# A change to a kernel

A Trainium2 kernel in raw Bass. Each change is traced through the code before it is run; then its result is given, and at the end why.

## The inputs

From the reference program:

~~~python
D_MODEL = 1024
BATCH = 1
SEQ = 1024
DEPTH = 2
N_MIXERS = 2
N_LAYERS_A = (DEPTH + 1) // 2
N_LAYERS_B = DEPTH // 2
CHUNK = 64
EPS = 1e-6
GDN_HEADS = 8
GDN_DK = 128
GDN_DV = 128
GDN_CONV = 4
GDN_QK = GDN_HEADS * GDN_DK
GDN_V = GDN_HEADS * GDN_DV
GDN_QKV = 2 * GDN_QK + GDN_V
GDN_IN = 2 * GDN_QK + 2 * GDN_V + 2 * GDN_HEADS
GLA_HEADS = 4
GLA_DK = D_MODEL // 2 // GLA_HEADS
GLA_DV = D_MODEL // GLA_HEADS
GLA_GATE_RANK = 16
GLA_TAU = 16.0
GLA_K = GLA_HEADS * GLA_DK
GLA_V = GLA_HEADS * GLA_DV
GLA_IN = 2 * GLA_K + 2 * GLA_V + GLA_GATE_RANK
D_FF = 2816
FFN_CONV = 3
kernel_name = "hybrid_gdn_gla_convglu_sandwich"
_drawn_inputs = setup_inputs
def setup_inputs(seed: int = 0) -> dict:
    key = jax.random.key(seed)
    ks = jax.random.split(key, 20)
    f32 = jnp.float32
    nrm = lambda k, shape, scale: jax.random.normal(k, shape, f32) * scale
    gain = lambda k, shape: 1.0 + 0.05 * jax.random.normal(k, shape, f32)
    dt = jnp.exp(jax.random.uniform(ks[4], (N_LAYERS_A, GDN_HEADS), f32,
                                    np.log(1e-3), np.log(1e-1)))
    return {
        "x": jax.random.normal(ks[0], (BATCH, SEQ, D_MODEL), f32),
        "gdn_w_in": nrm(ks[1], (N_LAYERS_A, D_MODEL, GDN_IN), D_MODEL ** -0.5),
        "gdn_conv_w": nrm(ks[2], (N_LAYERS_A, GDN_CONV, GDN_QKV), GDN_CONV ** -0.5),
        "gdn_a_log": jnp.log(jax.random.uniform(ks[3], (N_LAYERS_A, GDN_HEADS), f32, 1.0, 16.0)),
        "gdn_dt_bias": dt + jnp.log(-jnp.expm1(-dt)),
        "gdn_o_norm": gain(ks[5], (N_LAYERS_A, GDN_DV)),
        "gdn_w_out": nrm(ks[6], (N_LAYERS_A, GDN_V, D_MODEL), GDN_V ** -0.5),
        "gla_w_in": nrm(ks[7], (N_LAYERS_B, D_MODEL, GLA_IN), D_MODEL ** -0.5),
        "gla_w_gate_up": nrm(ks[8], (N_LAYERS_B, GLA_GATE_RANK, GLA_K), GLA_GATE_RANK ** -0.5),
        "gla_gate_bias": nrm(ks[9], (N_LAYERS_B, GLA_K), 0.1),
        "gla_o_norm": gain(ks[10], (N_LAYERS_B, GLA_DV)),
        "gla_w_out": nrm(ks[11], (N_LAYERS_B, GLA_V, D_MODEL), GLA_V ** -0.5),
        "mix_pre_norm": gain(ks[12], (DEPTH, D_MODEL)),
        "mix_post_norm": gain(ks[13], (DEPTH, D_MODEL)),
        "ffn_pre_norm": gain(ks[14], (DEPTH, D_MODEL)),
        "ffn_post_norm": gain(ks[15], (DEPTH, D_MODEL)),
        "ffn_w_up": nrm(ks[16], (DEPTH, D_MODEL, 2 * D_FF), D_MODEL ** -0.5),
        "ffn_conv_w": nrm(ks[17], (DEPTH, FFN_CONV, 2 * D_FF), FFN_CONV ** -0.5),
        "ffn_w_down": nrm(ks[18], (DEPTH, D_FF, D_MODEL), D_FF ** -0.5),
    }
def setup_inputs(seed=0):
    import zlib
    import numpy as np
    out = dict(_drawn_inputs(seed))
    spreads = {}
    factors = {}
    for name, (base, spread) in spreads.items():
        noise = np.random.default_rng([zlib.crc32(name.encode()), seed]).standard_normal(out[name].shape)
        drawn = base * np.exp(spread * noise) if base else spread * noise
        out[name] = __import__('jax').numpy.asarray(drawn.astype(out[name].dtype))
    for name, factor in factors.items():
        out[name] = (out[name] * factor).astype(out[name].dtype)
    return out
~~~

## The kernel

This version passes the check below. Parts that the changes do not touch are left out, as marked.

~~~python
# ... lines 1 to 3 stand in the diff
P = 128
T = 1024
D = 1024
KT = D // P
NT = T // P
HALF = 512
EPS = 1e-6
F32 = mybir.dt.float32
F32R = mybir.dt.float32r
# ... lines 13 to 16 left out
FT = D_FF // P
UP_TILES = 2 * FT
PAIR = 2
# ... lines 20 to 28 stand in the diff
def semaphores(nc, ctx, tag):
    made = []
    def sem(name):
        made.append(ctx.enter_context(nc.semaphore(tag + name)))
        return made[-1]
# ... lines 34 to 40 left out
def product3(pe, out, w_hi, w_lo, x_hi, x_lo, first, last):
    pe.matmul(out, w_hi, x_hi, start=first, stop=False)
    pe.matmul(out, w_hi, x_lo, start=False, stop=False)
    return pe.matmul(out, w_lo, x_hi, start=False, stop=last)
def ffn(nc, ctx, layer, w_up, conv_w, w_down, x_hi, x_lo, acc):
    sb, ps = buffers(nc, ctx)
    n_ = f"f{layer}_"
    sem = semaphores(nc, ctx, n_)
    raw = [sb(f"{n_}raw{i}", [P, D]) for i in range(RING)]
    w_hi = [sb(f"{n_}whi{i}", [P, D], F32R) for i in range(RING)]
    w_lo = [sb(f"{n_}wlo{i}", [P, D], F32R) for i in range(RING)]
# ... lines 52 to 63 left out
    s_conv = sem("conv_done")
# ... lines 65 to 69 left out
    s_free = sem("down_bank_free")
    def slot(c):
        return c % RING
    def turn(g, c):
        return 2 * g + c // RING
# ... lines 75 to 158 left out
        for half in range(2):
# ... lines 160 to 209 left out
        rows = slice(b // 2 * P, (b // 2 + 1) * P)
# ... lines 211 to 249 left out
def token_pass(nc, tag, consts, x_in, x_out, post_gain, pre_gain, x_hi, x_lo, acc=None, lead=None,
               mixed=None, w_out=None):
    ident, eps = consts["ident"], consts["eps"]
    ctx = ExitStack()
    with ctx:
        sb, ps = buffers(nc, ctx)
        n_ = tag + "_"
        sem = semaphores(nc, ctx, n_)
        def ring(name, shape, dt=F32, n=2):
            return [sb(f"{n_}{name}{i}", shape, dt) for i in range(n)]
        xt, xn, xs = (ring(x, [P, D]) for x in ("xt", "xn", "xs"))
        ss, std, rms = (ring(x, [P, 2]) for x in ("ss", "std", "rms"))
        post = sb(n_ + "post", [P, D])
        pre = sb(n_ + "pre", [P, D])
        turned = lead["turned"] if lead else [ps(f"{n_}turned{i}", [P, KT, P]) for i in range(2)]
        s_gain = sem("gains_loaded")
        s_xin = [sem(f"x_arrived{i}") for i in range(2)]
        s_xout = [sem(f"x_stored{i}") for i in range(2)]
        s_mstd = sem("m_deviation")
        s_post = sem("m_normed")
        s_xn = sem("x_updated")
        s_xstd = sem("x_deviation")
        s_xs = sem("x_normed")
        s_turn = sem("x_turned")
        s_xhi = sem("x_high")
        s_free = sem("turned_free")
# ... lines 276 to 287 left out
            s_ohi, s_olo = sem("mixed_high"), sem("mixed_low")
            s_m = sem("m_product_done")
# ... lines 290 to 294 left out
        def m_of(c, s):
            if w_out is not None:
                return m_ps[s][:, :]
            return acc[:, bass.ds(c, 1), :].rearrange("p a d -> p (a d)")
# ... lines 299 to 320 left out
            def load_x(c, s):
                sp.dma_start(xt[s][:, :], x_in[bass.ds(c, 1), :, :].rearrange("a p d -> p (a d)")) \
                    .then_inc(s_xin[s], 16)
# ... lines 324 to 326 left out
            def store(c, s):
                if x_out is not None:
                    sp.wait_ge(s_xn, c + 1)
                    sp.dma_start(x_out[bass.ds(c, 1), :, :].rearrange("a p d -> p (a d)"), xn[s][:, :]) \
                        .then_inc(s_xout[s], 16)
                else:
                    sp.wait_ge(s_xs, c + 1)
# ... lines 334 to 368 left out
            def m_deviation(i, s):
                if w_out is not None:
                    act.wait_ge(s_m, i * 2 + s + 1)
                if lead:
                    act.wait_ge(lead["added"], lead["added_before"] + 2 * (i * 2 + s + 1))
                if not first(i):
                    act.wait_ge(s_post, i * 2 + s - 1)
                act.activation(squares[:, :], m_of(i * 2 + s, s), ACT.Square, accum_out=ss[s][:, 0:1])
                act.drain()
                act.activation(std[s][:, 0:1], ss[s][:, 0:1], ACT.Sqrt, scale=1.0 / D,
                               bias=eps[:, 0:1]).then_inc(s_mstd, 1)
            def x_deviation(i, s):
                if post_gain is not None:
                    act.wait_ge(s_xn, i * 2 + s)
                else:
                    act.wait_ge(s_xin[1 - s], 16 * (i + s))
                act.activation(squares[:, :], updated[1 - s][:, :], ACT.Square, accum_out=ss[1 - s][:, 1:2])
                act.drain()
                act.activation(std[1 - s][:, 1:2], ss[1 - s][:, 1:2], ACT.Sqrt, scale=1.0 / D,
                               bias=eps[:, 0:1]).then_inc(s_xstd, 1)
# ... lines 389 to 488 left out
            def product(s, half, kt):
                cols = slice(half * HALF, (half + 1) * HALF)
                return product3(pe, m_ps[s][:, cols], o_hi[s][:, kt, :], o_lo[s][:, kt, :], w_hi[:, kt, cols],
                                w_lo[:, kt, cols], kt == 0, kt == KT - 1)
# ... lines 493 to 516 left out
    sb, _ = buffers(nc, ctx)
    ident = sb("ident", [P, P])
    upper = sb("upper", [P, P])
    ones = sb("ones", [P, P])
    eps = sb("eps", [P, 1])
# ... lines 522 to 546 left out
    return dict(ident=ident, upper=upper, ones=ones, eps=eps, masks=masks, ident_made=ident_made,
                masks_made=masks_made)
def first_pass(nc, consts, x_in, pre_gain, x_hi, x_lo):
    ident, eps = consts["ident"], consts["eps"]
    ctx = ExitStack()
    with ctx:
        sb, ps = buffers(nc, ctx)
        sem = semaphores(nc, ctx, "first_")
        RINGS = 4
        xt = [sb(f"first_xt{c}", [P, D]) for c in range(NT)]
        xs = [sb(f"first_xs{c}", [P, D]) for c in range(RINGS)]
        squares = sb("first_squares", [P, D])
        pre = sb("first_pre", [P, D])
        ss, std, rms = (sb(f"first_{x}", [P, NT]) for x in ("ss", "std", "rms"))
        turned = [ps(f"first_turned{i}", [P, KT, P]) for i in range(RINGS)]
        s_made = sem("identity_made")
        s_gain = sem("gain_loaded")
        s_x = [sem(f"x_arrived{c}") for c in range(NT)]
        s_std, s_xs = sem("x_deviation"), sem("x_normed")
        s_turn, s_hi, s_lo = sem("x_turned"), sem("x_high"), sem("x_low")
# ... lines 567 to 634 left out
B = 16
BLOCK8 = 136
JOINS = (4, 5, 6)
SLOTS = 2
def token_logits(pe, out, x_hi, x_lo, w_hi, w_lo):
    for half in range(2):
        t = slice(half * HALF, (half + 1) * HALF)
        for kt in range(KT):
            last = product3(pe, out[:, t], w_hi[:, kt, :], w_lo[:, kt, :], x_hi[:, kt, t], x_lo[:, kt, t],
                            kt == 0, kt == KT - 1)
    return last
def wide(column, n=P):
# ... lines 647 to 657 stand in the diff
        w_hi = [sb(f"g_whi{i}", [P, D], F32R) for i in range(SLOTS)]
        w_lo = [sb(f"g_wlo{i}", [P, D], F32R) for i in range(SLOTS)]
        pad = GDN_TAPS - 1
        u = [sb(f"g_u{i}", [P, pad + T]) for i in range(2)]
        taps = sb("g_taps", [P, 3 * H, GDN_TAPS])
        qT, kT, vT = (sb(f"g_{x}T", [P, T]) for x in "qkv")
        def chunks(name):
            return sb("g_" + name, [P, NT, P])
        kt = chunks("kt")
        kn = chunks("kn")
        kb = chunks("kb")
        vb = chunks("vb")
        decay = chunks("decay")
        from_start = chunks("fromstart")
        aT = chunks("aT")
        first = chunks("first")
        firstT = chunks("firstT")
        inv = chunks("inv")
        invT = chunks("invT")
        cT = chunks("cT")
        m1 = chunks("m1")
        attn = m1
        columns = sb("g_columns", [P, T])
        cumT = sb("g_cumT", [H * NT, P])
        wTn = chunks("wTn")
        qdT = chunks("qdT")
        on = chunks("on")
        zc = sb("g_zc", [P, T])
# ... lines 686 to 694 left out
        g_y, g_abs, g_den, g_log = (sb(f"g_gate{x}", [P, H, NT]) for x in ("y", "abs", "den", "log"))
        logitsT = m1[0:2 * H, :, :].rearrange("p c t -> p (c t)")
        chunk_decay = sb("g_cd", [P, NT])
        gain = sb("g_gain", [P, 1])
        ssk, stdk, rsk, ssq, stdq, rq = (sb(f"g_{x}", [P, NT]) for x in ("ssk", "stdk", "rsk", "ssq", "stdq", "rq"))
        factor = sb("g_factor", [P, NT])
# ... lines 701 to 706 stand in the diff
        lane_a = sb("g_lanea", [P, 2 * BLOCK8])
        lane_x = sb("g_lanex", [P, 2 * BLOCK8])
# ... lines 709 to 712 left out
        pa = ps("g_pa", [P, T])
        pm = ps("g_pm", [P, T])
        pt = ps("g_pt", [P, 2 * T])
# ... lines 716 to 721 left out
        def by_chunk(x, at=0):
# ... lines 723 to 732 left out
        s_a = sem("projection_half_done")
        s_u = sem("projection_half_evicted")
        s_conv, s_silu = sem("conv_done"), sem("conv_activated")
# ... lines 736 to 738 left out
        s_dm, s_dx = sem("decay_exponent_made"), sem("decay_exps_made")
# ... lines 740 to 745 left out
        s_ct, s_m1p, s_m1 = sem("coupling_made"), sem("coupling_product_done"), sem("coupling_product_copied")
        s_x, s_t = sem("join_products_done"), sem("blocks_joined")
        s_g, s_ap = sem("query_key_products_done"), sem("query_key_products_decayed")
        s_vtok, s_vb = sem("values_by_token_in_psum"), sem("values_scaled")
        s_kb, s_kn = sem("keys_decayed_from_start"), sem("keys_decayed_to_end")
        s_qd = sem("queries_decayed")
        s_w, s_wn = sem("w_product_done"), sem("w_copied")
        s_vnp, s_vn = sem("new_value_done"), sem("new_value_copied")
        s_kdp, s_state = sem("chunk_output_done"), sem("state_updated")
        s_oc, s_sqo = sem("output_copied"), sem("output_squares_made")
# ... lines 756 to 761 stand in the diff
            return isinstance(h, int) and h == H - 1
        def slot(k):
# ... lines 764 to 766 left out
        def halves(h, k, half):
            return 2 * (4 * h + k + 1) + half + 1
        block = ctx.enter_context(nc.Block())
        def heads(engine, body, after):
            body(0)
            with engine.Fori(1, H - 1) as h:
                body(h)
            body(H - 1)
            after(H)
        @block.sync
        def _(sp):
# ... lines 778 to 782 left out
            def store(h):
                sp.wait_ge(s_og, h + 1)
                sp.dma_start(mixed[bass.ds(h, 1), :, :].rearrange("a p t -> p (a t)"), zc[:, :]) \
                    .then_inc(s_ost, 16)
# ... lines 787 to 792 left out
            def load_columns(h):
                if not peeled(h):
                    sp.wait_ge(s_dx, 2 * h)
                sp.dma_start(columns[:, :], cum_rows[bass.ds(h, 1), :].partition_broadcast(P)).then_inc(s_col, 16)
            sp.wait_ge(s_cumT, 1)
            sp.dma_start(cum_rows.rearrange("h (c t) -> (h c) t", c=NT), cumT[:, :]).then_inc(s_rows, 16)
            sp.wait_ge(s_rows, 16)
            load_columns(0)
            def body(h):
                for k in (1, 2) if final(h) else (1, 2, 3, 4):
                    sp.wait_ge(s_lo, begun(h, k - SLOTS))
                    load(h, k)
                    if k == 1 and not final(h):
# ... lines 806 to 813 stand in the diff
                pool.memset(u[i][:, 0:pad], 0.0)
            pool.memset(lane_x[:, :], 0.0)
            pool.drain()
# ... lines 817 to 823 left out
            def coupling(h, n):
                if n:
                    pool.wait_ge(s_m1p, 2 * J * h + 2 * n)
# ... lines 827 to 846 left out
            def body(h):
# ... lines 848 to 856 left out
                coupling(h, 2)
                if not peeled(h):
                    pool.wait_ge(s_kdp, 8 * h)
# ... lines 860 to 869 stand in the diff
                s = slot(k)
                act.wait_ge(s_raw[s], 16 * (2 * h + (k + 1) // 2) + 16)
                if not (peeled(h) and k < 1):
                    act.wait_ge(s_a, halves(h, k - SLOTS, 1))
                act.activation(w_hi[s][:, :], raw[s][:, :], ACT.Copy).then_inc(s_hi, 1)
            def evict(h, k, half):
                cols = slice(half * HALF, (half + 1) * HALF)
                if k == 0 and not peeled(h):
                    act.wait_ge(s_g, h)
                act.wait_ge(s_a, halves(h, k, half))
                if k == 3 or (final(h) and k == 2):
                    if half == 0 and not peeled(h):
                        act.wait_ge(s_ost, 16 * h)
# ... lines 883 to 893 left out
            def decay_exps(h):
# ... lines 895 to 897 left out
                if not peeled(h):
                    act.wait_ge(s_qd, h)
                act.activation(from_start[:, :, :], by_chunk(columns), ACT.Exp).then_inc(s_dx, 1)
            def key_squares(h):
                act.wait_ge(s_ktok, h + 1)
                if not peeled(h):
                    act.wait_ge(s_ct, J * h)
                act.activation(aT[:, :, :], by_chunk(pm), ACT.Square).then_inc(s_ksq, 1)
                if not peeled(h):
                    act.wait_ge(s_kb, h)
                act.activation(kt[:, :, :], by_chunk(pm), ACT.Copy).then_inc(s_kc, 1)
# ... lines 909 to 916 stand in the diff
                              3: lambda: (evict(h, 0, 1), high(h, 2)),
                              5: lambda: evict(h, 1, 0),
                              6: lambda: silu(qT, 3 * h + 2)}
                for n in range(NT):
                    if scans:
                        act.wait_ge(s_vnp, 8 * (h - 1) + n + 1)
                        act.activation(vn[n % 2][:, :], pt[:, T:T + P], ACT.Copy).then_inc(s_vn, 1)
                    if n in beside:
                        beside[n]()
                if projects:
                    act.wait_ge(s_qtok, h + 1)
                    act.activation(wTn[:, :, :], by_chunk(pm), ACT.Square).then_inc(s_qsq, 1)
# ... lines 929 to 931 left out
            def output_copy(h):
                act.wait_ge(s_kdp, 8 * h + 8)
                act.activation(on[:, :, :], by_chunk(pt), ACT.Copy).then_inc(s_oc, 1)
                act.drain()
            def output_squares(h):
                act.activation(inv[:, :, :], on[:, :, :], ACT.Square).then_inc(s_sqo, 1)
            def output_deviation(h):
                act.wait_ge(s_sso, h + 1)
                act.activation(stdo[:, :], sso[:, :], ACT.Sqrt, scale=1.0 / P, bias=eps[:, 0:1]) \
                    .then_inc(s_stdo, 1)
            def output_norm(h):
                act.wait_ge(s_rso, h + 1)
                for c in range(NT):
                    ins = act.activation(on[:, c, :], on[:, c, :], ACT.Copy, scale=rso[:, c:c + 1])
                ins.then_inc(s_on, 1)
# ... lines 947 to 960 left out
            def prepare(h):
# ... lines 962 to 967 left out
                act.activation(stdq[:, :], ssq[:, :], ACT.Sqrt, bias=eps[:, 0:1]).then_inc(s_qstd, 1)
                if not peeled(h):
                    output_deviation(h - 1)
                    output_norm(h - 1)
# ... lines 972 to 982 stand in the diff
                act.wait_ge(s_w, h + 1)
                act.activation(wTn[:, :, :], by_chunk(pm), ACT.Copy, scale=-1.0).then_inc(s_wn, 1)
                if not final(h):
# ... lines 986 to 1003 left out
            act.activation(gate_hi[:, :, :], gate_raw[:, :, :], ACT.Copy).then_inc(s_gwhi, 1)
# ... lines 1005 to 1009 left out
            silu(kT, 1)
            decay_exps(0)
            key_squares(0)
            key_deviation(0)
# ... lines 1014 to 1021 stand in the diff
                w = taps[:, bass.ds(tap_row, 1), :]
                for n in some:
                    tap = pad - n
                    dve.drain()
                    if n == some[0]:
                        dve.wait_ge(s_u, landed)
# ... lines 1028 to 1165 left out
            def output_sums(h):
                dve.wait_ge(s_sqo, h + 1)
                dve.tensor_reduce(out=sso[:, :], in_=inv[:, :, :], axis=AX_X, op=ALU.add)
                dve.drain()
                dve.tensor_tensor(sso[:, :], sso[:, :], rq[:, :], ALU.mult)
                dve.drain()
                dve.tensor_tensor(sso[:, :], sso[:, :], rq[:, :], ALU.mult).then_inc(s_sso, 1)
            def output_norm(h):
                dve.wait_ge(s_stdo, h + 1)
                dve.reciprocal(rso[:, :], stdo[:, :])
                dve.drain()
                dve.tensor_tensor(rso[:, :], rso[:, :], rq[:, :], ALU.mult).then_inc(s_rso, 1)
            def output_gate(h):
                dve.wait_ge(s_oT, h + 1)
                dve.scalar_tensor_tensor(out=zc[:, :], in0=pm[:, :], scalar=gain[:, 0:1], in1=zc[:, :],
                                         op0=ALU.mult, op1=ALU.mult).then_inc(s_og, 1)
# ... lines 1182 to 1228 left out
            def make_gates():
# ... lines 1230 to 1255 left out
                dve.tensor_copy(g_y[:, :, :], cum_ps.rearrange("p (h c) -> p h c", h=H)).then_inc(s_cum, 1)
                dve.drain()
                dve.tensor_tensor(g_abs[:, :, :], total_ps.rearrange("p (h c) -> p h c", h=H),
                                  gates[:, :, G_CUM, :], ALU.subtract).then_inc(s_gr, 1)
# ... lines 1260 to 1265 left out
            conv(kT, u[0], 1, halves(0, -1, 1), range(GDN_TAPS))
            key_chain(0)
# ... lines 1268 to 1275 stand in the diff
                for n in some:
                    if final(h) and n >= 24:
                        return
                    k, half, part = n // 8, n // 4 % 2, n % 4
                    s = slot(k)
                    cols = slice(half * HALF, (half + 1) * HALF)
                    if part == 0:
                        pe.wait_ge(s_lo, begun(h, k))
                        if not (peeled(h) and n < 0):
                            pe.wait_ge(s_u, halves(h, k, half) - 2)
# ... lines 1286 to 1313 left out
            def turn(source):
                for c in range(NT):
                    last = pe.transpose(by_chunk(pm)[:, c, :], source[:, c, :], ident[:, :])
                return last
# ... lines 1318 to 1449 left out
            def scan(h):
                for c in range(NT):
                    scan_value(h - 1, c)
                    fill(h, 2 * c)
                    scan_output(h - 1, c)
                    if c == NT - 1:
                        queries_by_token(h)
                    fill(h, 2 * c + 1)
            def body(h):
                if peeled(h):
                    first_scan()
                else:
# ... lines 1462 to 1471 stand in the diff
GLA_DV = 256
GLA_RANK = 16
GLA_TILES = 6
GLA_TAU = 16.0
def gla(nc, consts, w_in, w_small, w_up, bias, o_gain, x_hi, x_lo, mixed):
    ident, eps, masks = consts["ident"], consts["eps"], consts["masks"]
# ... lines 1478 to 1481 left out
    ctx = ExitStack()
    with ctx:
        sb, ps = buffers(nc, ctx)
        sem = semaphores(nc, ctx, "l_")
        H = GLA_HEADS
        raw = [sb(f"l_raw{i}", [P, D]) for i in range(SLOTS)]
        w_hi = [sb(f"l_whi{i}", [P, D], F32R) for i in range(SLOTS)]
        w_lo = [sb(f"l_wlo{i}", [P, D], F32R) for i in range(SLOTS)]
# ... lines 1490 to 1496 left out
        keep = sb("l_keep", [P, NT, P])
        qT, kT, bh, attn, tmp, qd, kd = (sb("l_" + x, [P, T]) for x in ("qT", "kT", "bh", "attn", "tmp", "qd", "kd"))
        vT, r, rc, og, ex = ([sb(f"l_{x}{i}", [P, T]) for i in range(2)] for x in ("vT", "r", "rc", "og", "ex"))
        y, absolute = ex
        kt = sb("l_kt", [P, NT, P])
        v = sb("l_v", [P, NT, GLA_DV])
        on = sb("l_on", [P, NT, GLA_DV])
# ... lines 1504 to 1506 left out
        gain = sb("l_gain", [P, 2])
        pa = ps("l_pa", [P, T])
        pm = ps("l_pm", [P, T])
        pt = ps("l_pt", [P, 2 * T])
# ... lines 1511 to 1516 left out
        s_lraw, s_lhi, s_llo = sem("gate_w_raw"), sem("gate_w_high"), sem("gate_w_low")
# ... lines 1518 to 1521 left out
        s_a, s_u = sem("projection_half_done"), sem("projection_half_evicted")
# ... lines 1523 to 1530 left out
        s_kdp, s_o, s_state = sem("state_product_done"), sem("chunk_output_done"), sem("state_updated")
        s_sqo, s_sso, s_stdo = sem("output_squares_made"), sem("output_squares_summed"), sem("output_deviation")
        s_on, s_oT, s_og, s_ost = sem("output_normed"), sem("output_turned"), sem("output_gated"), sem("output_stored")
# ... lines 1534 to 1536 left out
        def heads(engine, body, after):
            body(0)
            with engine.Fori(1, H) as h:
                body(h)
            after(H)
# ... lines 1542 to 1546 left out
            def store(h):
                for j in range(2):
                    sp.wait_ge(s_og, 2 * h + j + 1)
                    sp.dma_start(mixed[bass.ds(2 * h + j, 1), :, :].rearrange("a p t -> p (a t)"), og[j][:, :]) \
                        .then_inc(s_ost, 16)
# ... lines 1552 to 1606 left out
            def output_squares(h):
                act.wait_ge(s_o, 8 * h + 8)
                act.activation(on[:, :, :], pt[:, :].rearrange("p (c d) -> p c d", c=NT), ACT.Square) \
                    .then_inc(s_sqo, 1)
            def output_deviation(h):
                act.wait_ge(s_sso, h + 1)
                act.activation(stdo[:, :], sso[:, :], ACT.Sqrt, scale=1.0 / GLA_DV, bias=eps[:, 0:1]) \
                    .then_inc(s_stdo, 1)
# ... lines 1615 to 1714 left out
            def output_sums(h):
                dve.wait_ge(s_sqo, h + 1)
                dve.tensor_reduce(out=sso[:, :], in_=on[:, :, :], axis=AX_X, op=ALU.add).then_inc(s_sso, 1)
            def output_norm(h):
                dve.wait_ge(s_stdo, h + 1)
                dve.reciprocal(rso[:, :], stdo[:, :])
                dve.drain()
                dve.tensor_tensor(on[:, :, :], pt[:, :].rearrange("p (c d) -> p c d", c=NT),
                                  wide(rso[:, :], GLA_DV), ALU.mult).then_inc(s_on, 1)
            def output_gate(h):
                dve.wait_ge(s_rc, h + 1)
                if not (isinstance(h, int) and h == 0):
                    dve.wait_ge(s_ost, 32 * h)
                dve.wait_ge(s_oT, h + 1)
                for j in range(2):
                    dve.scalar_tensor_tensor(out=og[j][:, :], in0=pt[:, j * T:(j + 1) * T], scalar=gain[:, j:j + 1],
                                             in1=rc[j][:, :], op0=ALU.mult, op1=ALU.mult).then_inc(s_og, 1)
# ... lines 1732 to 1788 left out
            def after(h):
                for c in range(NT - 1):
                    update_state(h - 1, c)
                output_sums(h - 1)
                output_norm(h - 1)
                output_gate(h - 1)
            heads(dve, body, after)
        @block.tensor
        def _(pe):
# ... lines 1798 to 1831 left out
            def turn(out, source):
                for c in range(NT):
                    last = pe.transpose(out[:, c, :], source[:, c, :], ident[:, :])
                return last
# ... lines 1836 to 1897 left out
            def body(h):
                project(h)
                prepare(h)
            def after(h):
                for n in range(NT):
                    scan_chunk(h - 1, n)
                output_turn(h - 1)
            pe.wait_ge(s_llo, 1)
            token_logits(pe, lowT_ps, x_hi, x_lo, low_hi, low_lo).then_inc(s_lowTp, 1)
            heads(pe, body, after)
def build_program(nc, x, gdn_w_in, gdn_w_gates, gdn_conv_w, gdn_a_log, gdn_dt_bias, gdn_o_gain, gdn_w_out,
                  gla_w_in, gla_w_low, gla_w_up, gla_bias, gla_o_gain, gla_w_out, mix_pre, mix_post, ffn_pre,
                  ffn_post, ffn_w_up, ffn_conv_w, ffn_w_down, out):
    x_mid = [nc.dram_tensor(f"x_mid{i}", (NT, P, D), F32, kind="Internal").ap() for i in range(3)]
    mixed = nc.dram_tensor("mixed", (KT, P, T), F32, kind="Internal").ap()
# ... lines 1913 to 1921 stand in the diff
                    lead = ffn(nc, stack, layer, ffn_w_up, ffn_conv_w, ffn_w_down, x_hi, x_lo, acc)
# ... lines 1923 to 1932 stand in the diff
                   mixed=mixed, w_out=gla_w_out)
        feed_forward(1, x_mid[2], out, None)
def kernel(**inputs):
    import numpy as np
    import concourse.bacc as bacc
# ... lines 1938 to 1960 left out
        "gdn_w_in": gdn_tiles,
# ... lines 1962 to 1989 left out
~~~

## The check

Each version is built for the chip and then run in the instruction-level simulator with its race detector on. The run must end, and the outputs must be finite and agree with the reference within bounds. A version can fail by a data race, a semaphore race, a deadlock, NaN or inf, wrong values, a read of memory that it has not written, or a refusal by the build. The simulator fills memory that was never written with NaN and refuses most reads of bytes that still belong to an earlier tile.

## Change 1, to the kernel above

~~~diff
--- before.py
+++ after.py
@@ -1,3 +1,4 @@
+import math
 from contextlib import ExitStack
 import concourse.bass as bass
 from concourse import mybir
@@ -20,9 +21,12 @@
 GROUPS = FT // PAIR
 FFN_TAPS = 3
 RING = 3
-def buffers(nc, ctx):
+def buffers(nc, ctx, home=None):
     def sb(name, shape, dt=F32):
-        return ctx.enter_context(nc.sbuf_tensor(name, shape, dt))
+        made = ctx.enter_context(nc.sbuf_tensor(name, shape, dt))
+        if home is not None:
+            home[made.name] = nc.sbuf_base - 4 * math.prod(shape[1:])
+        return made
     def ps(name, shape, dt=F32):
         return ctx.enter_context(nc.psum_tensor(name, shape, dt))
     return sb, ps
@@ -647,11 +651,227 @@
     return column.unsqueeze(2).to_broadcast([P, column.shape[1], n])
 def each(mask, n=NT):
     return mask.unsqueeze(1).to_broadcast([mask.shape[0], n, mask.shape[1]])
-def gdn(nc, consts, w_in, w_gates, conv_w, a_log, dt_bias, o_gain, x_hi, x_lo, mixed, cum_rows):
+def placed(nc, name, shape, dtype, offset):
+    return nc.alloc_sbuf_tensor_at(name, shape, dtype, offset=offset)
+def flat(x):
+    return x[:, :, :].rearrange("p c t -> p (c t)")
+def mixer_tail(nc, sem, eps, ident, w_out, mixed, x_in, x_out, post_gain, pre_gain, x_hi, x_lo, x_raw, early, w_hi, w_lo, w_raw,
+               acc, rows, scratch, part_ps, late_ps, turned):
+    E = len(acc)
+    ss, std, rms = scratch
+    xt, xn, xs = (rows[2 * n:2 * n + 2] for n in range(3))
+    post, pre = rows[6:8]
+    s_wraw = [sem(f"out_w_raw{n}") for n in range(KT)]
+    s_whi, s_wlo = sem("out_w_high"), sem("out_w_low")
+    s_oraw = [sem(f"mixed_arrived{n}") for n in range(NT)]
+    s_ohi, s_olo = sem("mixed_high"), sem("mixed_low")
+    s_part, s_kept = sem("early_part_done"), sem("early_part_kept")
+    s_lhi, s_llo = sem("last_mixed_high"), sem("last_mixed_low")
+    s_m, s_add = sem("m_product_done"), sem("m_parts_added")
+    s_gain = sem("gains_loaded")
+    s_xin, s_xout = ([sem(f"{x}{n}") for n in range(2)] for x in ("x_arrived", "x_stored"))
+    s_mstd, s_post, s_xn = sem("m_deviation"), sem("m_normed"), sem("x_updated")
+    s_xstd, s_xs, s_turn, s_xhi, s_free = (sem(x) for x in ("x_deviation", "x_normed", "x_turned", "x_high",
+                                                            "turned_free"))
+    def tokens(t):
+        return slice(t * P, (t + 1) * P)
+    def halves(half):
+        return slice(half * HALF, (half + 1) * HALF)
+    def m_ps(t):
+        return part_ps if t >= E and (t - E) % 2 == 0 else late_ps
+    def m_of(t):
+        return acc[t] if t < E else m_ps(t)[:, :]
+    class Sync:
+        @staticmethod
+        def weight(sp, kt):
+            sp.dma_start(w_raw[kt][:, :], w_out[kt]).then_inc(s_wraw[kt], 16)
+        @staticmethod
+        def mixed_tile(sp, t):
+            sp.dma_start(x_raw[:, 0:early, tokens(t)],
+                         mixed[0:early, :, tokens(t)].rearrange("k p t -> p k t")).then_inc(s_oraw[t], 16)
+        @staticmethod
+        def load_x(sp, t):
+            sp.dma_start(xt[t % 2], x_in[t]).then_inc(s_xin[t % 2], 16)
+        @staticmethod
+        def passes(sp):
+            sp.dma_start(post, post_gain.partition_broadcast(P)).then_inc(s_gain, 16)
+            Sync.load_x(sp, 0)
+            sp.dma_start(pre, pre_gain.partition_broadcast(P)).then_inc(s_gain, 16)
+            for t in range(NT):
+                if t >= 1:
+                    sp.wait_ge(s_xn, t)
+                    sp.dma_start(x_out[t - 1], xn[(t - 1) % 2]).then_inc(s_xout[(t - 1) % 2], 16)
+                if t + 1 < NT:
+                    Sync.load_x(sp, t + 1)
+            sp.wait_ge(s_xn, NT)
+            sp.dma_start(x_out[NT - 1], xn[(NT - 1) % 2]).then_inc(s_xout[(NT - 1) % 2], 16)
+            for n in range(2):
+                sp.wait_ge(s_xout[n], 16 * (NT // 2))
+    class Scalar:
+        @staticmethod
+        def weight(act, kt):
+            act.wait_ge(s_wraw[kt], 16)
+            act.activation(w_hi[kt][:, :], w_raw[kt][:, :], ACT.Copy).then_inc(s_whi, 1)
+        @staticmethod
+        def mixed_tile(act, t):
+            act.wait_ge(s_oraw[t], 16)
+            act.activation(x_hi[:, 0:early, tokens(t)], x_raw[:, 0:early, tokens(t)], ACT.Copy) \
+                .then_inc(s_ohi, 1)
+        @staticmethod
+        def keep(act, t, half):
+            act.wait_ge(s_part, 2 * t + half + 1)
+            act.activation(acc[t][:, halves(half)], part_ps[:, halves(half)], ACT.Copy).then_inc(s_kept, 1)
+        @staticmethod
+        def last_high(act, source, kt, half):
+            act.activation(x_hi[:, kt, halves(half)], source[:, halves(half)], ACT.Copy).then_inc(s_lhi, 1)
+        @staticmethod
+        def passes(act):
+            def m_deviation(t):
+                act.wait_ge(*((s_add, 2 * t + 2) if t < E else (s_m, t + 1)))
+                if t >= 2:
+                    act.wait_ge(s_xout[t % 2], 16 * (t // 2))
+                    act.wait_ge(s_xs, t - 1)
+                act.activation(xn[t % 2], m_of(t), ACT.Square, accum_out=ss[:, t:t + 1])
+                act.drain()
+                act.activation(std[:, t:t + 1], ss[:, t:t + 1], ACT.Sqrt, scale=1.0 / D,
+                               bias=eps[:, 0:1]).then_inc(s_mstd, 1)
+            def x_deviation(t):
+                act.wait_ge(s_xn, t + 1)
+                act.activation(xs[t % 2], xn[t % 2], ACT.Square, accum_out=ss[:, NT + t:NT + t + 1])
+                act.drain()
+                act.activation(std[:, NT + t:NT + t + 1], ss[:, NT + t:NT + t + 1], ACT.Sqrt, scale=1.0 / D,
+                               bias=eps[:, 0:1]).then_inc(s_xstd, 1)
+            def x_high(t):
+                act.wait_ge(s_turn, t + 1)
+                act.activation(x_hi[:, :, tokens(t)], turned[t % 2], ACT.Copy).then_inc(s_xhi, 1)
+            for t in range(NT + 2):
+                if t < NT:
+                    m_deviation(t)
+                if 0 <= t - 1 < NT:
+                    x_deviation(t - 1)
+                if t >= 2:
+                    x_high(t - 2)
+    class Pool:
+        @staticmethod
+        def weight(pool, kt):
+            pool.wait_ge(s_whi, kt + 1)
+            pool.tensor_tensor(w_lo[kt][:, :], w_raw[kt][:, :], w_hi[kt][:, :].bitcast(F32), ALU.subtract) \
+                .then_inc(s_wlo, 1)
+        @staticmethod
+        def mixed_tile(pool, t):
+            pool.wait_ge(s_ohi, t + 1)
+            lo, raw, hi = (x[:, 0:early, tokens(t)] for x in (x_lo, x_raw, x_hi))
+            pool.tensor_tensor(lo, raw, hi.bitcast(F32), ALU.subtract).then_inc(s_olo, 1)
+        @staticmethod
+        def passes(pool):
+            for t in range(NT):
+                pool.wait_ge(s_post, t + 1)
+                pool.wait_ge(s_xin[t % 2], 16 * (t // 2) + 16)
+                pool.tensor_tensor(xn[t % 2], xn[t % 2], xt[t % 2], ALU.add).then_inc(s_xn, 1)
+    class Vector:
+        @staticmethod
+        def last_low(dve, source, kt, half, count):
+            dve.wait_ge(s_lhi, count)
+            dve.tensor_tensor(x_lo[:, kt, halves(half)], source[:, halves(half)],
+                              x_hi[:, kt, halves(half)].bitcast(F32), ALU.subtract).then_inc(s_llo, 1)
+        @staticmethod
+        def passes(dve):
+            def add(t):
+                dve.wait_ge(s_m, t + 1)
+                for half in range(2):
+                    dve.tensor_tensor(acc[t][:, halves(half)], late_ps[:, halves(half)], acc[t][:, halves(half)],
+                                      ALU.add).then_inc(s_add, 1)
+            def m_normed(t):
+                dve.wait_ge(s_mstd, t + 1)
+                dve.reciprocal(rms[:, t:t + 1], std[:, t:t + 1])
+                dve.drain()
+                dve.scalar_tensor_tensor(out=xn[t % 2], in0=m_of(t), scalar=rms[:, t:t + 1], in1=post,
+                                         op0=ALU.mult, op1=ALU.mult).then_inc(s_post, 1)
+            def x_normed(t):
+                dve.wait_ge(s_xstd, t + 1)
+                dve.reciprocal(rms[:, NT + t:NT + t + 1], std[:, NT + t:NT + t + 1])
+                dve.drain()
+                dve.scalar_tensor_tensor(out=xs[t % 2], in0=xn[t % 2], scalar=rms[:, NT + t:NT + t + 1], in1=pre,
+                                         op0=ALU.mult, op1=ALU.mult).then_inc(s_xs, 1)
+            def x_low(t):
+                dve.wait_ge(s_xhi, t + 1)
+                dve.tensor_tensor(x_lo[:, :, tokens(t)], turned[t % 2], x_hi[:, :, tokens(t)].bitcast(F32),
+                                  ALU.subtract).then_inc(s_free, 1)
+            dve.wait_ge(s_kept, 2 * E)
+            add(0)
+            dve.wait_ge(s_gain, 32)
+            for t in range(NT + 2):
+                if t + 1 < E:
+                    add(t + 1)
+                if t < NT:
+                    m_normed(t)
+                if 0 <= t - 1 < NT:
+                    x_normed(t - 1)
+                if t >= 2:
+                    x_low(t - 2)
+    class Tensor:
+        units = early * 2 * (E + 1)
+        @staticmethod
+        def product(pe, out, t, half, kt, first, last):
+            return product3(pe, out[:, halves(half)], x_hi[:, kt, tokens(t)], x_lo[:, kt, tokens(t)],
+                            w_hi[kt][:, halves(half)], w_lo[kt][:, halves(half)], first, last)
+        @staticmethod
+        def parts(pe, some):
+            for n in some:
+                t, half, kt = n // (2 * early), n // early % 2, n % early
+                if t == 0 and half == 0:
+                    pe.wait_ge(s_wlo, kt + 1)
+                if kt == 0:
+                    pe.wait_ge(s_olo, t + 1)
+                    if t:
+                        pe.wait_ge(s_kept, 2 * t - 1 + half)
+                last = Tensor.product(pe, part_ps, t, half, kt, kt == 0, t < E and kt == early - 1)
+                if t < E and kt == early - 1:
+                    last.then_inc(s_part, 1)
+        @staticmethod
+        def late(pe, t, half):
+            for kt in range(early, KT):
+                last = Tensor.product(pe, m_ps(t), t, half, kt, t < E and kt == early, kt == KT - 1)
+            if half:
+                last.then_inc(s_m, 1)
+        @staticmethod
+        def passes(pe):
+            def turn(t):
+                pe.wait_ge(s_xs, t + 1)
+                if t >= 2:
+                    pe.wait_ge(s_free, t - 1)
+                for kt in range(KT):
+                    last = pe.transpose(turned[t % 2][:, kt, :], xs[t % 2][:, kt * P:(kt + 1) * P], ident[:, :])
+                last.then_inc(s_turn, 1)
+            pe.wait_ge(s_wlo, KT)
+            for t in range(E + 1):
+                pe.wait_ge(s_llo, (KT - early) * (1 if t < NT // 2 else 2))
+                if 1 <= t < E:
+                    pe.wait_ge(s_add, 2 * t)
+                for half in range(2):
+                    Tensor.late(pe, t, half)
+            turns = iter(range(NT))
+            for t in range(E + 1, NT):
+                pe.wait_ge(s_olo, t + 1)
+                if t == E + 1:
+                    pe.wait_ge(s_add, 2 * E)
+                else:
+                    pe.wait_ge(s_post, t - 1)
+                for half in range(2):
+                    for kt in range(early):
+                        Tensor.product(pe, m_ps(t), t, half, kt, kt == 0, False)
+                    Tensor.late(pe, t, half)
+                    turn(next(turns))
+            for t in turns:
+                turn(t)
+    return Sync, Scalar, Pool, Vector, Tensor
+def gdn(nc, consts, w_in, w_gates, conv_w, a_log, dt_bias, o_gain, x_hi, x_lo, x_raw, mixed, cum_rows, w_out, x_in, x_out,
+        post_gain, pre_gain):
     ident, upper, ones, eps = consts["ident"], consts["upper"], consts["ones"], consts["eps"]
     ctx = ExitStack()
     with ctx:
-        sb, ps = buffers(nc, ctx)
+        home = {}
+        sb, ps = buffers(nc, ctx, home)
         sem = semaphores(nc, ctx, "g_")
         H = GDN_HEADS
         raw = [sb(f"g_raw{i}", [P, D]) for i in range(SLOTS)]
@@ -701,6 +921,7 @@
         factor_end = sb("g_factorend", [P, NT])
         sso, stdo, rso = (sb(f"g_{x}", [P, NT]) for x in ("sso", "stdo", "rso"))
         masks = consts["masks"]
+        scratch = [sb(f"g_{x}", [P, 2 * NT]) for x in ("ss", "std", "rms")]
         near = sb("g_near", [P, NT, 2 * B])
         wide_row = sb("g_widerow", [P, 4 * B * B // 2])
         rowsT = sb("g_rowsT", [P, 4 * B * B // 2])
@@ -756,6 +977,19 @@
         s_sso, s_stdo = sem("output_squares_summed"), sem("output_deviation")
         s_on, s_oT, s_og, s_ost = sem("output_normed"), sem("output_turned"), sem("output_gated"), sem("output_stored")
         J = len(JOINS)
+        L = H - 1
+        homes = ((raw[0], w_hi[0]), (w_lo[0], columns), (u[1], first), (firstT, from_start), (u[0], raw[1]),
+                 (w_hi[1], w_lo[1]), (cT, aT), (kT, qT))
+        out_lo = [placed(nc, f"g_outlo{n}", [P, D], F32R, home[lo.name]) for n, (lo, _) in enumerate(homes)]
+        out_raw = [placed(nc, f"g_outraw{n}", [P, D], F32, home[lo.name]) for n, (lo, _) in enumerate(homes)]
+        out_hi = [placed(nc, f"g_outhi{n}", [P, D], F32R, home[hi.name]) for n, (_, hi) in enumerate(homes)]
+        kept = [vT[:, :], flat(kt), flat(decay), flat(kb)]
+        rows = [flat(x) for x in (invT, vb, wTn, m1, inv, on, kn, qdT)]
+        tail = mixer_tail(nc, sem, eps, ident, w_out, mixed, x_in, x_out, post_gain, pre_gain, x_hi, x_lo, x_raw, L,
+                          out_hi, out_lo, out_raw, kept, rows, scratch, pa, pt[:, 0:T],
+                          [pm[:, :].rearrange("p (k t) -> p k t", k=KT),
+                           pt[:, T:2 * T].rearrange("p (k t) -> p k t", k=KT)])
+        SyncTail, ScalarTail, PoolTail, VectorTail, TensorTail = tail
         def peeled(h):
             return isinstance(h, int) and h == 0
         def final(h):
@@ -806,8 +1040,27 @@
                         load_columns(h + 1)
                 if not peeled(h):
                     store(h - 1)
-            heads(sp, body, lambda h: store(h - 1))
-            sp.wait_ge(s_ost, 16 * H)
+            def after(h):
+                free = [((s_a, halves(L, 1, 1)),), ((s_dx, 2 * H),), ((s_conv, 3 * L + 2),),
+                        ((s_t, 2 * J * L + 2), (s_qd, H)), ((s_conv, 3 * L + 3), (s_a, halves(L, 2, 1)))]
+                for kt_, waits in enumerate(free):
+                    for s, count in waits:
+                        sp.wait_ge(s, count)
+                    SyncTail.weight(sp, kt_)
+                sp.wait_ge(s_ost, 16 * L)
+                SyncTail.mixed_tile(sp, 0)
+                SyncTail.weight(sp, 5)
+                sp.wait_ge(s_m1p, 2 * J * H)
+                SyncTail.weight(sp, 6)
+                SyncTail.mixed_tile(sp, 1)
+                sp.wait_ge(s_g, H)
+                SyncTail.weight(sp, 7)
+                for t in range(2, NT):
+                    SyncTail.mixed_tile(sp, t)
+                sp.wait_ge(s_kdp, 8 * H)
+                sp.wait_ge(s_oT, H)
+                SyncTail.passes(sp)
+            heads(sp, body, after)
         @block.gpsimd
         def _(pool):
             for i in range(2):
@@ -860,10 +1113,23 @@
                 pool.wait_ge(s_fac, h + 1)
                 pool.tensor_tensor(kn[:, :, :], kt[:, :, :], wide(factor_end[:, :]), ALU.mult).then_inc(s_kn, 1)
                 pool.wait_ge(s_kc, h + 1)
+                if final(h):
+                    PoolTail.weight(pool, 0)
                 pool.tensor_tensor(kb[:, :, :], kt[:, :, :], wide(hg[:, G_CUM_EXP, :]), ALU.mult).then_inc(s_kb, 1)
                 if not final(h):
                     split(h, 4)
-            heads(pool, body, lambda h: None)
+            def after(h):
+                for kt_ in range(1, 5):
+                    PoolTail.weight(pool, kt_)
+                PoolTail.mixed_tile(pool, 0)
+                PoolTail.weight(pool, 5)
+                PoolTail.weight(pool, 6)
+                PoolTail.mixed_tile(pool, 1)
+                PoolTail.weight(pool, 7)
+                for t in range(2, NT):
+                    PoolTail.mixed_tile(pool, t)
+                PoolTail.passes(pool)
+            heads(pool, body, after)
         @block.scalar
         def _(act):
             def high(h, k):
@@ -909,8 +1175,17 @@
             def key_deviation(h):
                 act.wait_ge(s_kss, h + 1)
                 act.activation(stdk[:, :], ssk[:, :], ACT.Sqrt, bias=eps[:, 0:1]).then_inc(s_kstd, 1)
+            def tail_beside():
+                return {0: lambda: ScalarTail.weight(act, 5),
+                        1: lambda: (ScalarTail.weight(act, 6), ScalarTail.mixed_tile(act, 1)),
+                        2: lambda: (ScalarTail.weight(act, 7), ScalarTail.mixed_tile(act, 2)),
+                        3: lambda: ScalarTail.keep(act, 0, 0),
+                        4: lambda: ScalarTail.mixed_tile(act, 3),
+                        5: lambda: ScalarTail.keep(act, 0, 1),
+                        6: lambda: ScalarTail.mixed_tile(act, 4),
+                        7: lambda: ScalarTail.keep(act, 1, 0)}
             def scan(h, projects, scans):
-                beside = {}
+                beside = {} if projects else tail_beside()
                 if projects:
                     beside = {0: lambda: high(h, 1),
                               1: lambda: evict(h, 0, 0),
@@ -972,11 +1247,19 @@
                 evict(h, 2, 0)
                 m1_copies(h, 1)
                 silu(vT, 3 * h + 3)
+                if final(h):
+                    ScalarTail.weight(act, 0)
+                    ScalarTail.weight(act, 1)
                 m1_copies(h, 2)
                 evict(h, 2, 1)
                 if not final(h):
                     high(h, 4)
+                else:
+                    for kt_ in range(2, 5):
+                        ScalarTail.weight(act, kt_)
                 scale_values(h)
+                if final(h):
+                    ScalarTail.mixed_tile(act, 0)
                 if not final(h):
                     evict(h, 3, 0)
                     silu(kT, 3 * h + 4)
@@ -1014,8 +1297,26 @@
             def body(h):
                 scan(h, True, not peeled(h))
                 prepare(h)
-            heads(act, body, lambda h: (scan(h, False, True), output_copy(h - 1), output_squares(h - 1), output_deviation(h - 1),
-                                        output_norm(h - 1)))
+            def after(h):
+                scan(h, False, True)
+                output_copy(h - 1)
+                output_squares(h - 1)
+                ScalarTail.keep(act, 1, 1)
+                output_deviation(h - 1)
+                output_norm(h - 1)
+                ScalarTail.keep(act, 2, 0)
+                ScalarTail.mixed_tile(act, 5)
+                ScalarTail.keep(act, 2, 1)
+                ScalarTail.mixed_tile(act, 6)
+                ScalarTail.keep(act, 3, 0)
+                for half in range(2):
+                    act.wait_ge(s_og, h + half)
+                    ScalarTail.last_high(act, zc, L, half)
+                    if half == 0:
+                        ScalarTail.keep(act, 3, 1)
+                ScalarTail.mixed_tile(act, 7)
+                ScalarTail.passes(act)
+            heads(act, body, after)
         @block.vector
         def _(dve):
             def conv(x, source, tap_row, landed, some):
@@ -1268,8 +1569,20 @@
             def body(h):
                 scan(h, True, not peeled(h))
                 prepare(h)
-            heads(dve, body, lambda h: (scan(h, False, True), output_sums(h - 1), output_norm(h - 1),
-                                        output_gate(h - 1)))
+            def after(h):
+                scan(h, False, True)
+                output_sums(h - 1)
+                output_norm(h - 1)
+                dve.wait_ge(s_oT, h)
+                for half in range(2):
+                    at = slice(half * HALF, (half + 1) * HALF)
+                    dve.scalar_tensor_tensor(out=zc[:, at], in0=pm[:, at], scalar=gain[:, 0:1], in1=zc[:, at],
+                                             op0=ALU.mult, op1=ALU.mult).then_inc(s_og, 1)
+                dve.drain()
+                for half in range(2):
+                    VectorTail.last_low(dve, zc, L, half, half + 1)
+                VectorTail.passes(dve)
+            heads(dve, body, after)
         @block.tensor
         def _(pe):
             def fill(h, *some):
@@ -1462,10 +1775,20 @@
                     scan(h)
                 prepare(h)
             def after(h):
+                pe.wait_ge(s_u, halves(L, 2, 1))
                 for n in range(NT):
                     scan_value(h - 1, n)
+                    if n:
+                        TensorTail.parts(pe, range(4 * n - 4, 4 * n - 2))
                     scan_output(h - 1, n)
+                    if n:
+                        TensorTail.parts(pe, range(4 * n - 2, 4 * n))
+                done = 4 * NT - 4
+                pe.wait_ge(s_oc, h)
+                TensorTail.parts(pe, range(done, done + 14))
                 output_turn(h - 1)
+                TensorTail.parts(pe, range(done + 14, TensorTail.units))
+                TensorTail.passes(pe)
             heads(pe, body, after)
 GLA_HEADS = 4
 GLA_DK = 128
@@ -1913,9 +2236,11 @@
     cum_rows = nc.dram_tensor("cum_rows", (GDN_HEADS, T), F32, kind="Internal").ap()
     with ExitStack() as ctx:
         consts = constants(nc, ctx)
-        sb, _ = buffers(nc, ctx)
+        home = {}
+        sb, _ = buffers(nc, ctx, home)
         x_hi = sb("x_hi", [P, KT, T], F32R)
         x_lo = sb("x_lo", [P, KT, T], F32R)
+        x_raw = placed(nc, "x_raw", [P, KT, T], F32, home[x_lo.name])
         def feed_forward(layer, x_in, x_out, pre_gain):
             with nc.sbuf_tensor(f"acc{layer}", [P, NT, D], F32) as acc:
                 with ExitStack() as stack:
@@ -1923,10 +2248,8 @@
                     token_pass(nc, f"after_ffn{layer}", consts, x_in, x_out, ffn_post[layer:layer + 1, :],
                                pre_gain, x_hi, x_lo, acc=acc, lead=lead)
         first_pass(nc, consts, x, mix_pre[0:1, :], x_hi, x_lo)
-        gdn(nc, consts, gdn_w_in, gdn_w_gates, gdn_conv_w, gdn_a_log, gdn_dt_bias, gdn_o_gain, x_hi, x_lo, mixed,
-            cum_rows)
-        token_pass(nc, "after_gdn", consts, x, x_mid[0], mix_post[0:1, :], ffn_pre[0:1, :], x_hi, x_lo,
-                   mixed=mixed, w_out=gdn_w_out)
+        gdn(nc, consts, gdn_w_in, gdn_w_gates, gdn_conv_w, gdn_a_log, gdn_dt_bias, gdn_o_gain, x_hi, x_lo, x_raw,
+            mixed, cum_rows, gdn_w_out, x, x_mid[0], mix_post[0:1, :], ffn_pre[0:1, :])
         feed_forward(0, x_mid[0], x_mid[1], mix_pre[1:2, :])
         gla(nc, consts, gla_w_in, gla_w_low, gla_w_up, gla_bias, gla_o_gain, x_hi, x_lo, mixed)
         token_pass(nc, "after_gla", consts, x_mid[1], x_mid[2], mix_post[1:2, :], ffn_pre[1:2, :], x_hi, x_lo,
~~~

### Trace

**Step 1, inventory in diff order.**
- `buffers` gains `home`, which records `nc.sbuf_base - 4 * prod`.
- `placed` and `flat` are new, and so is `mixer_tail` with about 39 semaphores.
- `gdn` gains `scratch` (three tiles of 64 bytes), eight `homes` pairs, `kept` (vT, kt, decay, kb) and `rows` (invT, vb, wTn, m1, inv, on, kn, qdT). PSUM roles: `part_ps`=pa, `late_ps`=pt[:,0:T], `turned`=pm and pt[:,T:2T].
- Sync `after`: weights, mixed tiles, passes.
- Pool: weight 0 before `kb`, the rest in `after`.
- Scalar: `tail_beside`, weights inside `prepare`, new `after`.
- Vector: gate in two halves, last_low, passes.
- Tensor: parts between scan steps, then passes.
- `build_program`: `x_raw` over `x_lo`; the `after_gdn` token pass is dropped.

**Step 2, addresses.** Could a padded allocation shift a home? Most tiles used are 4096 bytes, and `x_lo` is 32768. `u` is 1027*4 = 4108; if rounded to 4128, home is start+20 and the new tile ends at start+4116, inside the slot. The homes, `kept` and `rows` lists share no tile. `out_lo` and `out_raw` share bytes on purpose: Pool subtracts in place after `wait_ge(s_whi, kt + 1)`, when Scalar has finished reading raw. Whether the allocator accepts such overlays is not visible. The 192 added bytes are small.

**Step 3, weight homes freed.**
- Weight 0 waits `s_a` >= halves(7,1,1) = 62. The `slot` line is left out, but the raw count `2*h + (k+1)//2` puts odd k together; with (k+1)%2, k=1 uses slot 0 and k=2 uses slot 1, which agrees with weights 4 and 5 coming after 64.
- Weight 1: `s_dx` >= 16, the count that `load_columns` uses for reuse.
- Weight 2: `s_conv` >= 23 frees u[1]; `first` is written by Scalar only after `m1_copies(h, 2)`, past join 0.
- Weight 3: `s_t` covers join 0 and `s_qd` >= 8 covers `from_start`.
- Weight 6: `s_m1p` >= 48 is 6 per head times 8. Weight 7: `s_g` >= 8, with qT's decay already covered by `s_qd`.

**Step 4, can Scalar's early weights block?** Weight 0 needs Sync past `store(6)`. Scalar's `evict(h, 2, 0)` already waited `s_ost` >= 112, so that is done. Weight 4 needs `s_a` 64, already met by `evict(h, 2, 1)`. Weight 3 needs head 7's `s_qd`, while `scale_values` stands behind it. The line making `s_qd` is left out; nothing printed makes it depend on scaled values. This stays a modest open risk. Pool's weight 0 delays `kb`, but Scalar issues its half before anything printed that needs `kb`.

**Step 5, x_hi and x_lo.** Mixed tile 0 overwrites x_lo bytes after Sync waited `s_a` 64, the last projection. `s_ost` >= 112 means seven heads are in DRAM, and only `0:early` = 0:7 is read. Scalar waits `s_oraw[t]`, Pool `s_ohi`, Tensor `s_olo`. Row 7 comes from zc: `s_og` reaches 7 from earlier heads, then 8 and 9; Scalar waits h+half = 8 and 9. Vector drains before `last_low`, which also waits `s_lhi`.

**Step 6, parts by hand.** E=4, units = 7*2*5 = 70. The scan issues 0 to 27, then 28 to 41, the turn, and 42 to 69.
- n=1: units 0,1 follow scan_value(1), needing `s_wlo` 1 and 2 and `s_olo` 1; both come from work before or beside the scan.
- n=2: unit 5 needs weight 5 (beside 0), unit 6 needs weight 6 (beside 1); Scalar has issued both after its vn copies for n=0 and n=1.
- n=3: `keep(0,0)` waits `s_part` 1, given by unit 6.
- n=4: unit 13 gives 2, unit 14 waits `s_kept` 1. n=5: `keep(0,1)`.
- n=6: unit 20 gives 3, unit 21 waits `s_kept` 2. n=7: `keep(1,0)`, and unit 27 gives 4.
- Units 28 and 35 wait 3 and 4; `keep(1,1)` precedes `output_deviation`, so the turn is not starved.
- Units 42, 49, 56 and 63 wait 5, 6, 7, 8. `keep(3,1)` needs `s_og` 8 first, which Vector gives after `output_turn`, already issued. No cycle.

**Step 7, pa banks.** `s_u` >= 64 is 2 + 7*8 + 6, exactly all evictions. Each half is one 2 KiB bank. A rewrite of half 0 of t waits 2t-1, the keep of (t-1,0); half 1 waits 2t. Scalar therefore never reads the bank being written. The scan's chunk outputs and vn product lie in pt, so their `first_mm` clears do not reach pa, in line with the Trainium skill's PSUM page on zero regions.

**Step 8, kept tiles.** vT is overwritten at n=3, after its transposes in Tensor's order. kt is overwritten at n=7: `s_part` 3 follows `s_wlo` >= 2, and Pool's weight 1 comes after `kn` and `kb`. decay and kb are written after the scan.

**Step 9, late products.** t=0 writes pt[:,0:T] after `s_oc`. t=1..3 wait `s_add` 2, 4, 6. t=4 adds into pa with start False over open parts, waiting `s_llo` 2. t=5 goes to late_ps after `s_add` 8; t=6 to pa after `s_post` 5, the reader of t=4; t=7 to late_ps after `s_post` 6. For t>=5 kt 0 starts each bank and kt 7 stops it.

**Step 10, the passes' cycle.** Turns 0,1 sit in t=5, 2,3 in t=6, 4,5 in t=7, then 6,7. Turn 0 needs x_normed(0), which Vector issues at t=1; add(3) comes at the start of Vector's t=2, before x_low(0), so `s_add` 8 arrives. Turn 2 needs `s_post` 5: m_deviation(4) needs `s_m` 5 and precedes x_high(2). m_deviation(7) needs `s_m` 8, issued after turn 4, which needs `s_xs` 5 and `s_free` 3, both earlier. It closes.

**Step 11, pass rings.** Sync loads kn, qdT, invT and vb after `s_oT` 8, past all scan reads by Tensor. xn reuse waits `s_xout` and `s_xs`. xs rewrite in x_deviation(t) follows x_high(t-2), which waited for that turn. xt reload waits `s_xn`. pm as `turned[0]` follows the gate through `s_xs`. x_high(t) follows turn(t), issued after every product on tokens t; the Trainium skill's TensorE page gives in-order matmul completion. Stores end at 64 per semaphore.

**Step 12, operands.** Pool touches SBUF only. Vector's add and gate each take one PSUM input. Every drain between a statistic and its use is present.

**Step 13, weighing.** No fault was found. The riskiest new access is the tail weights over live scan tiles, closed by the `free` list and the `s_m1p` and `s_g` waits; the order behind `s_qd` and the overlay allocator are the unseen parts. The forecast is a pass.

Verdict before the run: it passes the check (chance of passing: 80 in 100).

### Result

The version passed the check.

## Why change 1 passed

A near version failed with a semaphore race:

~~~text
SemaphoreRace: Activation (I-1128) waits for semaphore $187 g_out_w_raw >= 16, which can be met by SP (I-459) (incremented it to 16) and also by SP (I-466) (incremented it to 64): on hardware the wait may pass after either.
~~~

From that version to this one:

~~~diff
--- before.py
+++ after.py
@@ -662,11 +662,13 @@
     xt, xn, xs = (rows[2 * n:2 * n + 2] for n in range(3))
     post, pre = rows[6:8]
-    s_wraw, s_whi, s_wlo = sem("out_w_raw"), sem("out_w_high"), sem("out_w_low")
-    s_oraw, s_ohi, s_olo = sem("mixed_arrived"), sem("mixed_high"), sem("mixed_low")
+    s_wraw = [sem(f"out_w_raw{n}") for n in range(KT)]
+    s_whi, s_wlo = sem("out_w_high"), sem("out_w_low")
+    s_oraw = [sem(f"mixed_arrived{n}") for n in range(NT)]
+    s_ohi, s_olo = sem("mixed_high"), sem("mixed_low")
     s_part, s_kept = sem("early_part_done"), sem("early_part_kept")
     s_lhi, s_llo = sem("last_mixed_high"), sem("last_mixed_low")
     s_m, s_add = sem("m_product_done"), sem("m_parts_added")
     s_gain = sem("gains_loaded")
-    s_xin, s_xout = sem("x_arrived"), sem("x_stored")
+    s_xin, s_xout = ([sem(f"{x}{n}") for n in range(2)] for x in ("x_arrived", "x_stored"))
     s_mstd, s_post, s_xn = sem("m_deviation"), sem("m_normed"), sem("x_updated")
     s_xstd, s_xs, s_turn, s_xhi, s_free = (sem(x) for x in ("x_deviation", "x_normed", "x_turned", "x_high",
@@ -683,12 +685,12 @@
         @staticmethod
         def weight(sp, kt):
-            sp.dma_start(w_raw[kt][:, :], w_out[kt]).then_inc(s_wraw, 16)
+            sp.dma_start(w_raw[kt][:, :], w_out[kt]).then_inc(s_wraw[kt], 16)
         @staticmethod
         def mixed_tile(sp, t):
             sp.dma_start(x_raw[:, 0:early, tokens(t)],
-                         mixed[0:early, :, tokens(t)].rearrange("k p t -> p k t")).then_inc(s_oraw, 16)
+                         mixed[0:early, :, tokens(t)].rearrange("k p t -> p k t")).then_inc(s_oraw[t], 16)
         @staticmethod
         def load_x(sp, t):
-            sp.dma_start(xt[t % 2], x_in[t]).then_inc(s_xin, 16)
+            sp.dma_start(xt[t % 2], x_in[t]).then_inc(s_xin[t % 2], 16)
         @staticmethod
         def passes(sp):
@@ -699,18 +701,19 @@
                 if t >= 1:
                     sp.wait_ge(s_xn, t)
-                    sp.dma_start(x_out[t - 1], xn[(t - 1) % 2]).then_inc(s_xout, 16)
+                    sp.dma_start(x_out[t - 1], xn[(t - 1) % 2]).then_inc(s_xout[(t - 1) % 2], 16)
                 if t + 1 < NT:
                     Sync.load_x(sp, t + 1)
             sp.wait_ge(s_xn, NT)
-            sp.dma_start(x_out[NT - 1], xn[(NT - 1) % 2]).then_inc(s_xout, 16)
-            sp.wait_ge(s_xout, 16 * NT)
+            sp.dma_start(x_out[NT - 1], xn[(NT - 1) % 2]).then_inc(s_xout[(NT - 1) % 2], 16)
+            for n in range(2):
+                sp.wait_ge(s_xout[n], 16 * (NT // 2))
     class Scalar:
         @staticmethod
         def weight(act, kt):
-            act.wait_ge(s_wraw, 16 * kt + 16)
+            act.wait_ge(s_wraw[kt], 16)
             act.activation(w_hi[kt][:, :], w_raw[kt][:, :], ACT.Copy).then_inc(s_whi, 1)
         @staticmethod
         def mixed_tile(act, t):
-            act.wait_ge(s_oraw, 16 * t + 16)
+            act.wait_ge(s_oraw[t], 16)
             act.activation(x_hi[:, 0:early, tokens(t)], x_raw[:, 0:early, tokens(t)], ACT.Copy) \
                 .then_inc(s_ohi, 1)
@@ -727,5 +730,6 @@
                 act.wait_ge(*((s_add, 2 * t + 2) if t < E else (s_m, t + 1)))
                 if t >= 2:
-                    act.wait_ge(s_xout, 16 * (t - 1))
+                    act.wait_ge(s_xout[t % 2], 16 * (t // 2))
+                    act.wait_ge(s_xs, t - 1)
                 act.activation(xn[t % 2], m_of(t), ACT.Square, accum_out=ss[:, t:t + 1])
                 act.drain()
@@ -763,5 +767,5 @@
             for t in range(NT):
                 pool.wait_ge(s_post, t + 1)
-                pool.wait_ge(s_xin, 16 * t + 16)
+                pool.wait_ge(s_xin[t % 2], 16 * (t // 2) + 16)
                 pool.tensor_tensor(xn[t % 2], xn[t % 2], xt[t % 2], ALU.add).then_inc(s_xn, 1)
     class Vector:
@@ -1177,7 +1181,8 @@
                         2: lambda: (ScalarTail.weight(act, 7), ScalarTail.mixed_tile(act, 2)),
                         3: lambda: ScalarTail.keep(act, 0, 0),
-                        4: lambda: (ScalarTail.keep(act, 0, 1), ScalarTail.mixed_tile(act, 3)),
-                        5: lambda: (ScalarTail.keep(act, 1, 0), ScalarTail.mixed_tile(act, 4)),
-                        6: lambda: ScalarTail.keep(act, 1, 1)}
+                        4: lambda: ScalarTail.mixed_tile(act, 3),
+                        5: lambda: ScalarTail.keep(act, 0, 1),
+                        6: lambda: ScalarTail.mixed_tile(act, 4),
+                        7: lambda: ScalarTail.keep(act, 1, 0)}
             def scan(h, projects, scans):
                 beside = {} if projects else tail_beside()
@@ -1297,7 +1302,8 @@
                 output_copy(h - 1)
                 output_squares(h - 1)
-                ScalarTail.keep(act, 2, 0)
+                ScalarTail.keep(act, 1, 1)
                 output_deviation(h - 1)
                 output_norm(h - 1)
+                ScalarTail.keep(act, 2, 0)
                 ScalarTail.mixed_tile(act, 5)
                 ScalarTail.keep(act, 2, 1)
~~~

The place where the near version broke is completion counting on the tail's DMAs. Sync can issue several weight loads before Scalar has consumed the first.

The near version put all of them on one `s_wraw`, and Scalar waited `16 * kt + 16`. Its run names Scalar's wait for `g_out_w_raw >= 16`, which SP I-459 (to 16) or SP I-466 (to 64, so the fourth load) can meet. The Trainium skill's DMA page gives the same rule: a DMA's increments come from up to 16 engines that finish independently, so two DMAs in flight on one semaphore can fill each other's count.

Here `.then_inc(s_wraw[kt], 16)` with `act.wait_ge(s_wraw[kt], 16)` leaves one DMA per semaphore, and `s_oraw[t]` does the same for mixed tiles. `s_xin` and `s_xout` use two semaphores by parity, which suffices. Load t+2 is issued after `sp.wait_ge(s_xn, t)` for the next count, hence after Pool waited for load t. Store t follows `act.wait_ge(s_xout[t % 2], 16 * (t // 2))`.

The added `act.wait_ge(s_xs, t - 1)` orders the rewrite of `xn[t % 2]` after Vector's `x_normed(t - 2)`. Moving `keep(1, 1)` out of `beside[6]` puts it after unit 27, which Tensor issues after `scan_output(h - 1, 7)`. What the near version would do at those two places was not run.

On a chip. No chip run of this version is shown, and a pass in the simulator leaves that open.

The trace in hindsight. The forecast was right. The recounts hold: 39 semaphores, 62 and 64 for `s_a`, 23 for `s_conv`, 48 for `s_m1p`, 70 units, 64 per store semaphore. Steps 5 and 11 quote the `s_oraw[t]` wait and the store total, but no step asks whether two DMAs in flight share a semaphore, which is what the near version failed on. Step 6 closes the keep and part order, and step 11 the `s_xs` wait. Step 2 left the overlay allocator open and step 4 the producer of `s_qd`; the result settles both for this build and simulator. Step 3's slot formula, step 7's placing of the scan products and step 4's view of `scale_values` rested partly on left-out lines.

To carry over. When a change prefetches several DMAs ahead of their consumer, check for each wait that every later DMA on the same semaphore that the wait does not count is ordered after the wait or after the increments it counted: for instance one semaphore per load, or a ring whose reissue is ordered after the earlier wait or after those increments, or, as with `s_gain` here, one wait that counts all the loads.
